# A change to a kernel

A Trainium2 kernel in Tile. Each change is traced through the code before it is run; then its result is given, and at the end why.

## The inputs

From the reference program:

~~~python
D_MODEL = 2048
BATCH = 1
SEQ = 256
DEPTH = 1
DEC_BATCH = 1
DEC_SEQ = 32
PAST_LEN = 256
CHUNK = 64
MIX_WIDTH = D_MODEL
GLA_WIDTH = MIX_WIDTH // 2
FOX_WIDTH = MIX_WIDTH - GLA_WIDTH
GLA_HEADS = 4
GLA_DV = GLA_WIDTH // GLA_HEADS
GLA_DK = GLA_DV // 2
GLA_RANK = 16
GLA_TAU = 16.0
FOX_HD = 128
FOX_HEADS = FOX_WIDTH // FOX_HD
FOX_QBLK = 128
D_FF = 4 * D_MODEL
EPS = 1e-6
PROJ_SIZES = (GLA_HEADS * GLA_DK, GLA_HEADS * GLA_DK, GLA_WIDTH, GLA_RANK, GLA_WIDTH,
              FOX_WIDTH, FOX_WIDTH, FOX_WIDTH, FOX_HEADS)
PROJ_WIDTH = 2 * GLA_HEADS * GLA_DK + 2 * GLA_WIDTH + GLA_RANK + 3 * FOX_WIDTH + FOX_HEADS
kernel_name = "hymba_gla_fox_stream_step"
_drawn_inputs = setup_inputs
def setup_inputs(seed: int = 0) -> dict:
    key = jax.random.key(seed)
    ks = jax.random.split(key, 20)
    def nrm(k, shape, scale=1.0):
        return jax.random.normal(k, shape, jnp.float32) * scale
    def gain(k, shape):
        return 1.0 + 0.05 * jax.random.normal(k, shape, jnp.float32)
    return {
        "x_prompt": nrm(ks[0], (BATCH, SEQ, D_MODEL)),
        "x_sample": nrm(ks[1], (DEC_BATCH, DEC_SEQ, D_MODEL)),
        "cache_fox_k": nrm(ks[2], (DEPTH, DEC_BATCH, PAST_LEN, FOX_HEADS, FOX_HD)),
        "cache_fox_v": nrm(ks[3], (DEPTH, DEC_BATCH, PAST_LEN, FOX_HEADS, FOX_HD)),
        "cache_fox_logf": jax.nn.log_sigmoid(nrm(ks[4], (DEPTH, DEC_BATCH, PAST_LEN, FOX_HEADS)) + 2.0),
        "state_gla": nrm(ks[5], (DEPTH, DEC_BATCH, GLA_HEADS, GLA_DK, GLA_DV), 0.5),
        "g_mix_pre": gain(ks[6], (DEPTH, D_MODEL)),
        "w_in": nrm(ks[7], (DEPTH, D_MODEL, PROJ_WIDTH), D_MODEL ** -0.5),
        "w_gla_gate_up": nrm(ks[8], (DEPTH, GLA_RANK, GLA_HEADS * GLA_DK), GLA_RANK ** -0.5),
        "b_gla_gate": nrm(ks[9], (DEPTH, GLA_HEADS * GLA_DK), 0.1),
        "b_fox_f": nrm(ks[10], (DEPTH, FOX_HEADS), 0.1),
        "g_gla_onorm": gain(ks[11], (DEPTH, GLA_WIDTH)),
        "w_out": nrm(ks[12], (DEPTH, MIX_WIDTH, D_MODEL), MIX_WIDTH ** -0.5),
        "g_mix_post": gain(ks[13], (DEPTH, D_MODEL)),
        "g_mlp_pre": gain(ks[14], (DEPTH, D_MODEL)),
        "w_mlp_up": nrm(ks[15], (DEPTH, D_MODEL, D_FF), D_MODEL ** -0.5),
        "w_mlp_down": nrm(ks[16], (DEPTH, D_FF, D_MODEL), D_FF ** -0.5),
        "g_mlp_post": gain(ks[17], (DEPTH, D_MODEL)),
    }
def setup_inputs(seed=0):
    import zlib
    import numpy as np
    out = dict(_drawn_inputs(seed))
    spreads = {}
    factors = {}
    for name, (base, spread) in spreads.items():
        noise = np.random.default_rng([zlib.crc32(name.encode()), seed]).standard_normal(out[name].shape)
        drawn = base * np.exp(spread * noise) if base else spread * noise
        out[name] = __import__('jax').numpy.asarray(drawn.astype(out[name].dtype))
    for name, factor in factors.items():
        out[name] = (out[name] * factor).astype(out[name].dtype)
    return out
~~~

## The kernel

This version passes the check below. Parts that the changes do not touch are left out, as marked.

~~~python
from collections import deque
from contextlib import ExitStack, nullcontext
import concourse.bass as bass
import concourse.tile as tile
from concourse import bass_utils, mybir
from concourse._compat import with_exitstack
F32 = mybir.dt.float32
F32R = mybir.dt.float32r
I32 = mybir.dt.int32
AF = mybir.ActivationFunctionType
ALU = mybir.AluOpType
AX = mybir.AxisListType
P = 128
D = 2048
KT = D // P
SEQ = 256
DEC = 32
PAST = 256
T = SEQ + DEC
CHUNK = 64
GH, DK, DV = 4, 128, 256
RANK = 16
TAU = 16.0
FH, HD = 8, 128
DFF = 4 * D
EPS = 1e-6
NEG = 1e30
C_QG, C_KG, C_VG, C_LR, C_RG, C_QF, C_KF, C_VF, C_FL = 0, 512, 1024, 2048, 2064, 3088, 4112, 5136, 6160
FL0 = 96
CW = 512
WARM = 8
LEAD = 4
VECTORS = (("pre", 16), ("post", 16), ("mpre", 16), ("mpost", 16), ("on", 8), ("bg", 4))
KP = 2
NO = CW // P
NP = KT // KP
@with_exitstack
def hymba_step(
    ctx: ExitStack,
    tc: tile.TileContext,
    x_prompt, x_sample, x_t, vectors, w_small, b_fox, cache_kt, cache_v, cache_logft, state_gla,
    w_in, w_gate_up, w_out, w_up, w_down,
    y_prompt, y_sample, fk_t, fv_p, fl_t, st_p, fv_s, st_s,
):
    nc = tc.nc
    V, S, G, PE = nc.vector, nc.scalar, nc.gpsimd, nc.tensor
    const = ctx.enter_context(tc.tile_pool(name="const", bufs=1))
    actp = ctx.enter_context(tc.tile_pool(name="actp", bufs=1))
    resp = ctx.enter_context(tc.tile_pool(name="resp", bufs=1))
    wst = ctx.enter_context(tc.tile_pool(name="wst", bufs=4))
    wsp = ctx.enter_context(tc.tile_pool(name="wsp", bufs=4))
    dram = ctx.enter_context(tc.tile_pool(name="dram", bufs=1, space=bass.MemoryType.DRAM))
    ps = ctx.enter_context(tc.tile_pool(name="ps", bufs=4, space=bass.MemoryType.PSUM))
    with tc.high_priority():
        S.preload_act_table_set("natural_log_exp_and_others")
    def soon(offset=400):
        return tc.high_priority(offset=min(offset, tc.cur_priority))
    def accum():
        return ps.tile([P, 512], F32, name="acc", tag="acc", bufs=4)
    def aux():
        return ps.tile([P, 512], F32, name="aux", tag="aux", bufs=4)
    ones = const.tile([P, P], F32, name="ones")
    ones_r = const.tile([P, P], F32R, name="ones_r")
    eps_t = const.tile([P, 1], F32, name="eps_t")
    ident = const.tile([P, P], F32, name="ident")
    with tc.high_priority():
        V.memset(ones, 1.0)
        V.memset(ones_r.bitcast(F32), 1.0)
        V.memset(eps_t, EPS)
# ... lines 70 to 76 left out
    vec = const.tile([P, r0], F32, name="vec")
    def vcol(nm, k):
        return vec[:, rows[nm] + k:rows[nm] + k + 1]
    chunks = []
    low_first = [p for p in range(NP)]
    high_first = low_first[NP // 2:] + low_first[:NP // 2]
    Wi = w_in[0]
    z_order = [("qg", 0, C_QG), ("kg", 0, C_KG), ("vg", 0, C_VG), ("vg", 1, C_VG + CW)]
    for g in range(2):
        z_order += [("qf", g, C_QF + g * CW), ("kf", g, C_KF + g * CW), ("vf", g, C_VF + g * CW)]
    z_order += [("rg", 0, C_RG), ("rg", 1, C_RG + CW)]
    for nm, i, c0 in z_order:
        chunks.append((Wi[:, c0:c0 + CW], high_first if (nm, i) == ("rg", 1) else low_first))
    nz = len(z_order)
    NC = D // CW
    for j in range(NC):
        chunks.append((w_out[0][:, j * CW:(j + 1) * CW], high_first))
    NB = DFF // D
    for b in range(NB):
        for j in range(NC):
            chunks.append((w_up[0][:, b * D + j * CW:b * D + (j + 1) * CW], low_first))
        for j in range(NC):
            chunks.append((w_down[0][b * D:(b + 1) * D, j * CW:(j + 1) * CW], low_first))
    staged, sent, ready, held = {}, {}, {}, {}
    def stage(i):
        if i >= NP * len(chunks) or i in staged:
            return
        src, order = chunks[i // NP]
        k0 = order[i % NP] * KP
        st = wst.tile([P, KP, CW], F32, name="wstage", tag="wstage")
        n = 1 if i == 0 else KP
        with soon() if i >= NP else nullcontext():
            for a in range(0, KP, n):
                sent[i] = nc.sync.dma_start(out=st[:, a:a + n, :], in_=src[(k0 + a) * P:(k0 + a + n) * P, :]
                                            .rearrange("(k p) c -> p k c", p=P))
        staged[i] = st
    def split(i):
        if i >= NP * len(chunks) or i in ready:
            return
        stage(i)
        st = staged[i]
        hi = wsp.tile([P, KP, CW], F32R, name="whi", tag="whi")
        lo = wsp.tile([P, KP, CW], F32R, name="wlo", tag="wlo")
        with ExitStack() as when:
            if i >= NP:
                when.enter_context(soon())
            if i in held:
                for ins in held[i]:
                    when.enter_context(tc.issue_after(ins))
            n = 1 if i == 0 else KP
            for a in range(0, KP, n):
                for ins in held.get((i, a), ()):
                    when.enter_context(tc.issue_after(ins))
                S.copy(out=hi[:, a:a + n, :], in_=st[:, a:a + n, :])
                V.tensor_tensor(out=lo[:, a:a + n, :], in0=st[:, a:a + n, :], in1=hi[:, a:a + n, :].bitcast(F32),
                                op=ALU.subtract)
        ready[i] = hi, lo
    background = deque()
    def tick(n=1):
        for _ in range(n):
            for _ in range(len(background)):
                g = background.popleft()
                r = next(g, None)
                if r is not None:
                    background.append(g)
                if r is not False:
                    break
    def drain():
        while background:
            tick()
    def gemm(ci, a_hi, a_lo, steps=1, ahead=2, own=0, done=None, then={}):
        accs = [accum() for _ in range(NO)]
        def products(p, o):
            hi, lo = ready[ci * NP + p]
            sl, out = slice(o * P, (o + 1) * P), accs[o][:, 0:T]
            for kk in range(KP):
                k = chunks[ci][1][p] * KP + kk
                PE.matmul(out=out, lhsT=hi[:, kk, sl], rhs=a_hi[k], start=(p == 0 and kk == 0), stop=False)
                PE.matmul(out=out, lhsT=hi[:, kk, sl], rhs=a_lo[k], start=False, stop=False)
                PE.matmul(out=out, lhsT=lo[:, kk, sl], rhs=a_hi[k], start=False,
                          stop=(p == NP - 1 and kk == KP - 1))
        for p in range(NP - own):
            i = ci * NP + p
            split(i)
            for n in range(1, ahead + 1):
                stage(i + n + 1)
                if ahead == 2 or p + n < NP + 2:
                    split(i + n)
            for o in range(NO):
                products(p, o)
            if p in then:
                background.append(then[p]())
            tick(steps)
        for p in range(NP - own, NP):
            split(ci * NP + p)
        for o in range(NO if own else 0):
            for p in range(NP - own, NP):
                products(p, o)
            done(o, accs[o])
        return accs
    def act_tiles():
        hi = [actp.tile([P, T], F32R, name=f"ah{k}", tag=f"ah{k}") for k in range(KT)]
        lo = [actp.tile([P, T], F32R, name=f"al{k}", tag=f"al{k}") for k in range(KT)]
        return hi, lo
    def rstd(tile_, ms, n, out):
        v, r, t = tile_(), tile_(), tile_()
        S.activation(out=r, in_=ms, func=AF.Ln, scale=1.0 / n, bias=eps_t)
        V.tensor_scalar(out=v, in0=ms, scalar1=1.0 / n, scalar2=EPS, op0=ALU.mult, op1=ALU.add)
        S.activation(out=r, in_=r, func=AF.Exp, scale=-0.5)
        V.scalar_tensor_tensor(out=t, in0=r, scalar=-0.5, in1=v, op0=ALU.mult, op1=ALU.mult)
        V.tensor_tensor(out=t, in0=t, in1=r, op=ALU.mult)
        V.scalar_tensor_tensor(out=out, in0=t, scalar=1.5, in1=r, op0=ALU.add, op1=ALU.mult)
    def tok_tile():
        return const.tile([P, 3], F32, name="tok", tag="tok", bufs=4)
    def broadcast_tokens(r, out):
        for t in range(3):
            n = P if t < 2 else DEC
            PE.matmul(out=out[:, t * P:t * P + n], lhsT=r[0:n, t:t + 1].broadcast_to([n, P]), rhs=ident[0:n, 0:n],
                      start=True, stop=True)
    def token_sums(pn, parts):
        for i, sq in enumerate(parts):
            last = i == len(parts) - 1
            with ExitStack() as high:
                if not last:
                    high.enter_context(soon())
                PE.matmul(out=pn[:, 0:1], lhsT=sq[:, 0:P], rhs=ones[:, 0:1], start=(i == 0), stop=False)
                for c in range(4):
                    PE.matmul(out=pn[32 * c:32 * c + DEC, 2:3], lhsT=sq[:, SEQ:T], rhs=ones[:, 0:1],
                              start=False, stop=False)
                mm = PE.matmul(out=pn[:, 1:2], lhsT=sq[:, P:SEQ], rhs=ones[:, 0:1], start=False, stop=last)
        return mm
    csc = dram.tile([FH, SEQ + PAST + DEC], F32, name="csc")
    xT2 = [resp.tile([P, 2, T], F32, name=f"xT{k}", tag=f"r{k}") for k in range(KT // 2)]
    xT = [xT2[k // 2][:, k % 2, :] for k in range(KT)]
    rstd0 = const.tile([P, T], F32, name="rstd0")
    with ExitStack() as zc:
        zp = zc.enter_context(tc.tile_pool(name="zp", bufs=1))
        def t288():
            return zp.tile([P, T], F32, name="t288", tag="t288", bufs=13)
        def t384():
            return fox["pool"].tile([P, 384], F32, name="t384", tag="t384", bufs=4)
        h_hi, h_lo = act_tiles()
        xc = ExitStack()
        xin = xc.enter_context(tc.tile_pool(name="xin", bufs=1))
        xs = xin.tile([DEC, D], F32, name="xs")
        xn = [xin.tile([P, 2, CW], F32, name=f"xn{q}") for q in range(4)]
        def x_pair(i):
            nc.sync.dma_start(out=xT2[i], in_=x_t[:, 2 * i:2 * i + 2, :])
        with tc.high_priority():
            S.dma_start(out=xT[0], in_=x_t[:, 0, :])
            S.dma_start(out=vec, in_=vectors)
            stage(0)
            nc.sync.dma_start(out=xT[1], in_=x_t[:, 1, :])
            for i in range(1, 4):
                x_pair(i)
                stage(i)
            x_pair(4)
        ssq = xin.tile([P, 3, 4], F32, name="ssq")
        V.memset(ssq, 0.0)
        junk = xin.tile([P, 512], F32, name="junk", tag="junk")
        def warm_up(n):
            w = aux()
            for _ in range(n):
                PE.matmul(out=w[:, 0:P], lhsT=ones, rhs=ones, start=True, stop=True)
        warm_up(WARM)
        def x_tiles():
            hi = None
            for k in range(KT):
                if k % 2 == 0 and k >= 10:
                    x_pair(k // 2)
                g = vcol("pre", k)
                with tc.issue_after(hi.ins) if k else nullcontext():
                    hi = S.activation(out=h_hi[k], in_=xT[k], func=AF.Copy, scale=g)
                V.scalar_tensor_tensor(out=h_lo[k], in0=xT[k], scalar=g, in1=h_hi[k].bitcast(F32),
                                       op0=ALU.mult, op1=ALU.subtract)
                held[(0, 1) if k == 0 else (k // 2, 0)] = [hi.ins]
                if k == 0:
                    split(0)
                yield True
        def sums():
            for q in range(4):
                cs = slice(q * CW, (q + 1) * CW)
                with tc.issue_after(sent[5 + q].ins):
                    nc.sync.dma_start(out=xn[q], in_=x_prompt[0][:, cs].rearrange("(t p) c -> p t c", p=P))
                    if q == 0:
                        nc.sync.dma_start(out=xs, in_=x_sample[0])
                yield True
            for q in range(4):
                for t in range(2):
                    S.activation(out=junk, in_=xn[q][:, t, :], func=AF.Square, accum_out=ssq[:, t, q:q + 1])
                S.activation(out=junk[0:DEC, :], in_=xs[:, q * CW:(q + 1) * CW], func=AF.Square,
                             accum_out=ssq[0:DEC, 2, q:q + 1])
                yield True
        background.append(x_tiles())
        tick(LEAD)
        def input_norm():
            ms = tok_tile()
            V.tensor_reduce(out=ms, in_=ssq, axis=AX.X, op=ALU.add)
            r = tok_tile()
            rstd(tok_tile, ms, D, r)
            pb = aux()
            broadcast_tokens(r, pb)
            V.tensor_copy(out=rstd0, in_=pb[:, 0:T])
        def evac(acc, scale=1.0):
            z = zp.tile([P, T], F32, name="zt", tag="zt", bufs=22)
            with soon():
                V.scalar_tensor_tensor(out=z, in0=acc[:, 0:T], scalar=scale, in1=rstd0, op0=ALU.mult, op1=ALU.mult)
            return z
        z = {}
        accs = gemm(0, h_hi, h_lo, 2, then={5: sums})
        drain()
        input_norm()
        z["qg", 0] = [evac(a) for a in accs]
        xc.close()
        glc = ExitStack()
        glp = glc.enter_context(tc.tile_pool(name="glp", bufs=1))
        def o_tile(k, name="oT"):
            return zp.tile([P, T], F32, name=f"{name}{k}", tag=f"oT{k}")
        oT = [o_tile(k) for k in range(8)]
        wsm = zp.tile([P, KT, RANK + FH], F32, name="wsm")
        bfx = zp.tile([P, 1], F32, name="bfx")
        cl = zp.tile([P, PAST], F32, name="cl")
        with nc.allow_non_contiguous_dma(reason="narrow columns"), tc.issue_after(sent[NP].ins):
            nc.sync.dma_start(out=wsm, in_=w_small)
            nc.sync.dma_start(out=bfx[FL0:FL0 + FH, :], in_=b_fox.rearrange("o h -> h o"))
            nc.sync.dma_start(out=cl[FL0:FL0 + FH, :], in_=cache_logft)
        pick = zp.tile([P, P], F32, name="pick")
        G.memset(pick, 0.0)
        for at, c0, n in ((0, 0, RANK), (32, 0, RANK), (64, 0, RANK), (FL0, RANK, FH)):
            for q in range(4):
                G.tensor_tensor(out=pick[:, at:at + n], in0=pick[:, at:at + n],
                                in1=ident[:, 32 * q + c0:32 * q + c0 + n], op=ALU.add)
        wgu = glp.tile([P, GH * DK], F32, name="wgu")
        wgr = glp.tile([P, GH * DK], F32R, name="wgr")
        G.memset(wgr.bitcast(F32), 0.0)
        for q in (0, 32, 64):
            S.dma_start(out=wgu[q:q + RANK, :], in_=w_gate_up[0])
            S.copy(out=wgr[q:q + RANK, :], in_=wgu[q:q + RANK, :])
        V.tensor_tensor(out=wgr[32:32 + RANK, :], in0=wgu[32:32 + RANK, :], in1=wgr[32:32 + RANK, :].bitcast(F32),
                        op=ALU.subtract)
        am = glp.tile([P, P], F32, name="am")
        G.memset(am, 1.0)
        G.affine_select(out=am, in_=am, compare_op=ALU.is_ge, fill=0.0, base=0, pattern=[[1, P]],
                        channel_multiplier=-1)
        G.memset(am[0:CHUNK, CHUNK:P], 0.0)
        smask = glp.tile([P, T], F32, name="smask")
        G.memset(smask, 1.0)
        for n in range(5):
            G.memset(smask[:, n * CHUNK:n * CHUNK + 1], 0.0)
        att_t = [glp.tile([P, 3, P], F32, name=f"att{i}") for i in range(GH)]
        ats_t = [glp.tile([DEC, DEC], F32, name=f"ats{i}") for i in range(GH)]
        for i in range(GH):
            G.memset(att_t[i], 0.0)
            G.memset(ats_t[i], 0.0)
        zr = glp.tile([P, T], F32R, name="zr")
        G.memset(zr.bitcast(F32), 0.0)
        def log_sigmoid(out, in_, bias, n0, n1, w, pool_t):
            e, u, l = pool_t(), pool_t(), pool_t()
            sl = (slice(n0, n1), slice(0, w))
            S.activation(out=e[sl], in_=in_, func=AF.Abs, bias=bias)
            S.activation(out=e[sl], in_=e[sl], func=AF.Exp, scale=-1.0)
            V.tensor_scalar(out=u[sl], in0=e[sl], scalar1=1.0, scalar2=None, op0=ALU.add)
            S.activation(out=l[sl], in_=u[sl], func=AF.Ln)
            V.scalar_tensor_tensor(out=u[sl], in0=u[sl], scalar=-1.0, in1=e[sl], op0=ALU.add, op1=ALU.subtract)
            V.tensor_tensor(out=l[sl], in0=l[sl], in1=u[sl], op=ALU.subtract)
            V.tensor_scalar(out=u[sl], in0=in_, scalar1=bias, scalar2=0.0, op0=ALU.add, op1=ALU.min)
            V.tensor_tensor(out=out, in0=u[sl], in1=l[sl], op=ALU.subtract)
        FL = slice(FL0, FL0 + FH)
        lf = zp.tile([P, T], F32, name="lf")
        cc = zp.tile([P, SEQ + PAST + DEC], F32, name="cc")
        cq = zp.tile([P, 2, FH], F32, name="cq")
        cqs = zp.tile([P, 2], F32, name="cqs")
        cS = zp.tile([P, 2, PAST + DEC], F32, name="cS")
        def small_tile():
            wr = wsp.tile([P, KT, 32], F32, name="wr", tag="whi")
            G.memset(wr, 0.0)
            V.tensor_tensor(out=wr[:, :, 0:RANK + FH], in0=wsm,
                            in1=vec[:, 0:KT].unsqueeze(2).broadcast_to([P, KT, RANK + FH]), op=ALU.mult)
            acc = aux()
            for k in range(KT):
                q = 32 * (k % 4)
                PE.matmul(out=acc[q:q + 32, 0:T], lhsT=wr[:, k, :], rhs=xT[k], start=(k < 4), stop=(k >= KT - 4))
            zq = t288()
            V.tensor_tensor(out=zq, in0=acc[:, 0:T], in1=rstd0, op=ALU.mult)
            zs = aux()
            PE.matmul(out=zs[:, 0:T], lhsT=pick, rhs=zq, start=True, stop=True)
            for q in (0, 32):
                S.copy(out=zr[q:q + RANK, :], in_=zs[q:q + RANK, 0:T])
            rs = slice(64, 64 + RANK)
            S.copy(out=zr[rs, :], in_=zs[rs, 0:T])
            V.tensor_tensor(out=zr[rs, :], in0=zs[rs, 0:T], in1=zr[rs, :].bitcast(F32), op=ALU.subtract)
            log_sigmoid(lf[FL, :], zs[FL, 0:T], bfx[FL, :], FL0, FL0 + FH, T, t288)
            G.dma_start(out=fl_t, in_=lf[FL, :])
            on = t288()
            V.memset(on, 1.0)
            V.tensor_tensor_scan(out=cc[FL, 0:SEQ], data0=on[FL, 0:SEQ], data1=lf[FL, 0:SEQ], initial=0.0,
                                 op0=ALU.mult, op1=ALU.add)
            V.tensor_tensor_scan(out=cc[FL, SEQ:SEQ + PAST], data0=on[FL, 0:PAST], data1=cl[FL, 0:PAST],
                                 initial=0.0, op0=ALU.mult, op1=ALU.add)
            V.tensor_tensor_scan(out=cc[FL, SEQ + PAST:], data0=on[FL, 0:DEC], data1=lf[FL, SEQ:T],
                                 initial=cc[FL, SEQ + PAST - 1:SEQ + PAST], op0=ALU.mult, op1=ALU.add)
            G.dma_start(out=csc, in_=cc[FL, :])
            pq = aux()
# ... lines 380 to 382 left out
            for g in range(2):
                for h in range(4):
                    hp = slice(32 * h, 32 * h + DEC)
                    row = csc[4 * g + h:4 * g + h + 1, :]
                    G.dma_start(out=cS[hp, g, :], in_=row[:, SEQ:].broadcast_to([DEC, PAST + DEC]))
                    with nc.allow_non_contiguous_dma(reason="a column"):
                        G.dma_start(out=cqs[hp, g:g + 1], in_=row[:, SEQ + PAST:].rearrange("o q -> q o"))
            for h in range(4):
                hp = slice(32 * h, 32 * h + DEC)
                G.affine_select(out=cS[hp, :, PAST:], in_=cS[hp, :, PAST:], compare_op=ALU.is_ge, fill=NEG, base=0,
                                pattern=[[0, 2], [-1, DEC]], channel_multiplier=1)
        def to_tokens(src, dst):
            pt = aux()
            for t in range(3):
                n = P if t < 2 else DEC
                PE.transpose(out=pt[0:n, t * P:(t + 1) * P], in_=src[:, t * P:t * P + n], identity=ident)
            S.copy(out=dst[:, 0:2, :], in_=pt[:, 0:2 * P].rearrange("p (t c) -> p t c", c=P))
            S.copy(out=dst[0:DEC, 2, :], in_=pt[0:DEC, 2 * P:3 * P])
        def gla_head(h):
            pg = aux()
            PE.matmul(out=pg[:, 0:T], lhsT=wgr[:, h * DK:(h + 1) * DK], rhs=zr, start=True, stop=True)
            qT, kT = z["qg", 0][h], z["kg", 0][h]
            b = t288()
            log_sigmoid(b, pg[:, 0:T], vcol("bg", h), 0, P, T, t288)
            V.tensor_tensor_scan(out=b, data0=smask, data1=b, initial=0.0, op0=ALU.mult, op1=ALU.add)
            e1, e2, e3 = t288(), o_tile(8 + h, "ki"), o_tile(12 + h, "ke")
            bl = b[:, 0:SEQ].rearrange("p (n c) -> p n c", c=CHUNK)
            G.tensor_tensor(out=e3[:, 0:SEQ].rearrange("p (n c) -> p n c", c=CHUNK),
                            in0=bl[:, :, CHUNK - 1:CHUNK].broadcast_to([P, 4, CHUNK]), in1=bl, op=ALU.subtract)
            G.tensor_tensor(out=e3[:, SEQ:T], in0=b[:, T - 1:T].broadcast_to([P, DEC]), in1=b[:, SEQ:T],
                            op=ALU.subtract)
            S.activation(out=e1, in_=b, func=AF.Exp, scale=1.0 / TAU)
            S.activation(out=e2, in_=b, func=AF.Exp, scale=-1.0 / TAU)
            S.activation(out=e3, in_=e3, func=AF.Exp, scale=1.0 / TAU)
            dec = glp.tile([P, 5], F32, name="dec", tag="dec", bufs=GH)
            G.tensor_copy(out=dec[:, 0:4], in_=e1[:, CHUNK - 1:SEQ:CHUNK])
            G.tensor_copy(out=dec[:, 4:5], in_=e1[:, T - 1:T])
            qi, ki, ke = t288(), e2, e3
            V.scalar_tensor_tensor(out=qi, in0=qT, scalar=DK ** -0.5, in1=e1, op0=ALU.mult, op1=ALU.mult)
            V.tensor_tensor(out=ki, in0=kT, in1=e2, op=ALU.mult)
            G.tensor_tensor(out=ke, in0=kT, in1=e3, op=ALU.mult)
            yield True
            c0, c1, c2, c3 = (slice(n * CHUNK, (n + 1) * CHUNK) for n in range(4))
            kd = glp.tile([P, 2 * CHUNK], F32, name="kd", tag="kd", bufs=2)
            kp, q3 = kd[:, 0:CHUNK], kd[:, CHUNK:]
            V.tensor_scalar_mul(out=kp, in0=ke[:, c0], scalar1=dec[:, 1:2])
            V.tensor_scalar_mul(out=q3, in0=qi[:, c3], scalar1=dec[:, 2:3])
            kf = glp.tile([P, T], F32, name="kf", tag="kf", bufs=2)
            G.tensor_tensor(out=dec[:, 2:3], in0=dec[:, 2:3], in1=dec[:, 3:4], op=ALU.mult)
            G.tensor_scalar_mul(out=kf[:, c0], in0=kp, scalar1=dec[:, 2:3])
            G.tensor_scalar_mul(out=kf[:, c1], in0=ke[:, c1], scalar1=dec[:, 2:3])
            G.tensor_scalar_mul(out=kf[:, c2], in0=ke[:, c2], scalar1=dec[:, 3:4])
            G.tensor_copy(out=kf[:, 3 * CHUNK:T], in_=ke[:, 3 * CHUNK:T])
            pa = aux()
            for t in range(3):
                n = P if t < 2 else DEC
                sl = slice(t * P, t * P + n)
                PE.matmul(out=pa[0:n, sl], lhsT=ki[:, sl], rhs=qi[:, sl], start=True, stop=True)
            at, ats = att_t[h], ats_t[h]
            V.copy_predicated(out=at[:, 0:3:2, :], mask=am.bitcast(I32).unsqueeze(1).broadcast_to([P, 2, P]),
                              data=pa[:, 0:SEQ].rearrange("p (t c) -> p t c", c=P))
            V.copy_predicated(out=ats, mask=am[0:DEC, 0:DEC].bitcast(I32), data=pa[0:DEC, SEQ:T])
            px = aux()
            lower, upper = slice(0, CHUNK), slice(CHUNK, P)
            for rows_, cols, keys, queries in (
                (lower, c0, kp, qi[:, c2]), (upper, c0, ke[:, c1], qi[:, c2]),
                (lower, c1, kp, q3), (upper, c1, ke[:, c1], q3),
                (lower, c2, ke[:, c0], qi[:, c1]), (lower, c3, ke[:, c2], qi[:, c3]),
            ):
                PE.matmul(out=px[rows_, cols], lhsT=keys, rhs=queries, start=True, stop=True)
            S.copy(out=at[:, 1, :], in_=px[:, 0:P])
            S.copy(out=at[lower, 0:3:2, upper], in_=px[lower, P:SEQ].rearrange("p (t c) -> p t c", c=CHUNK))
            kN = glp.tile([P, 3, DK], F32, name="kNg", tag="kNg", bufs=GH)
            to_tokens(kf, kN)
            s_in = glp.tile([P, DV], F32, name="s_in", tag="s_in", bufs=GH)
            S.dma_start(out=s_in, in_=state_gla[0, 0, h])
            yield True
            while ("vg", h // 2) not in z:
                yield False
            vN = glp.tile([P, 3, DV], F32, name="vNg", tag="vNg", bufs=2)
            for j in range(2):
                to_tokens(z["vg", h // 2][2 * (h % 2) + j], vN[:, :, j * P:(j + 1) * P])
            yield True
            pk = aux()
            for t in range(2):
                PE.matmul(out=pk[:, 0:DV], lhsT=kN[:, t, :], rhs=vN[:, t, :], start=(t == 0), stop=(t == 1))
            PE.matmul(out=pk[:, DV:], lhsT=kN[0:DEC, 2, :], rhs=vN[0:DEC, 2, :], start=True, stop=True)
            fin = [glp.tile([P, DV], F32, name="gst", tag="gst", bufs=3) for _ in range(2)]
            S.copy(out=fin[0], in_=pk[:, 0:DV])
            V.scalar_tensor_tensor(out=fin[1], in0=s_in, scalar=dec[:, 4:5], in1=pk[:, DV:], op0=ALU.mult, op1=ALU.add)
            G.dma_start(out=st_p[0, 0, h], in_=fin[0])
            G.dma_start(out=st_s[0, 0, h], in_=fin[1])
            yield True
            sq = [t288(), t288()]
            for j in range(2):
                o = aux()
                vs = slice(j * P, (j + 1) * P)
                PE.matmul(out=o[:, 0:SEQ], lhsT=vN[:, 0, vs], rhs=at[:, 0:2, :], start=True, stop=False)
                PE.matmul(out=o[:, P:SEQ], lhsT=vN[:, 1, vs], rhs=at[:, 2, :], start=False, stop=False)
                PE.matmul(out=o[:, SEQ:T], lhsT=vN[0:DEC, 2, vs], rhs=ats, start=False, stop=False)
                PE.matmul(out=o[:, SEQ:T], lhsT=s_in[:, vs], rhs=qi[:, SEQ:T], start=False, stop=True)
                S.activation(out=sq[j], in_=o[:, 0:T], func=AF.Square)
                V.tensor_copy(out=oT[2 * h + j], in_=o[:, 0:T])
            G.tensor_tensor(out=sq[0], in0=sq[0], in1=sq[1], op=ALU.add)
            yield True
            pn = aux()
            hi, lo = (zp.tile([P, T], F32R, name="sqr", tag="t288", bufs=13) for _ in range(2))
            S.copy(out=hi, in_=sq[0])
            V.tensor_tensor(out=lo, in0=sq[0], in1=hi.bitcast(F32), op=ALU.subtract)
            PE.matmul(out=pn[:, 0:T], lhsT=ones_r, rhs=hi, start=True, stop=False)
            PE.matmul(out=pn[:, 0:T], lhsT=ones_r, rhs=lo, start=False, stop=True)
            r = t288()
            rstd(t288, pn[:, 0:T], DV, r)
            for j in range(2):
                k = 2 * h + j
                V.scalar_tensor_tensor(out=oT[k], in0=oT[k], scalar=vcol("on", k), in1=r,
                                       op0=ALU.mult, op1=ALU.mult)
            yield True
        fox = {}
        def fox_group(g):
            hs = slice(4 * g * HD, (4 * g + 4) * HD)
            kc = fox["pool"].tile([P, 4, PAST + DEC], F32, name="kc", tag="kc")
            vc = fox["pool"].tile([P, 2, 4 * HD], F32, name="vc", tag="vc")
            S.dma_start(out=kc[:, :, 0:PAST], in_=cache_kt[4 * g:4 * g + 4].rearrange("h d s -> d h s"))
            S.dma_start(out=vc, in_=cache_v[0, 0].rearrange("(t p) h d -> p t (h d)", p=P)[:, :, hs])
            cP = fox["pool"].tile([P, 4, SEQ], F32, name="cP", tag="cP")
            G.dma_start(out=cP, in_=csc[4 * g:4 * g + 4, 0:SEQ].unsqueeze(0).broadcast_to([P, 4, SEQ]))
            cD = fox["pool"].tile([P, 4, P], F32, name="cD", tag="cD")
# ... lines 511 to 513 left out
            vN = fox["pool"].tile([P, 3, 4 * HD], F32, name="vN", tag="vN")
            fox.update(kc=kc, vc=vc, cP=cP, cD=cD, vN=vN, heads=0)
        def fox_head(g, j):
            h = 4 * g + j
            qT, kT = z["qf", g][j], z["kf", g][j]
            hs = slice(j * HD, (j + 1) * HD)
            vN = fox["vN"][:, :, hs]
            cP, cD = fox["cP"], fox["cD"]
# ... lines 522 to 525 left out
            mx = zp.tile([P, 2], F32, name="mx", tag="mx", bufs=3)
            sm = zp.tile([P, 2], F32, name="sm", tag="sm", bufs=3)
            pT = t384()
            blocks = ((slice(0, P), cD), (slice(P, P + SEQ), cP))
            for i, (bs, ck) in enumerate(blocks):
                V.scalar_tensor_tensor(out=s[:, bs], in0=pa[:, bs], scalar=cq[:, i, h:h + 1], in1=ck[:, j, :],
                                       op0=ALU.add, op1=ALU.subtract)
                V.tensor_reduce(out=mx[:, i:i + 1], in_=s[:, bs], axis=AX.X, op=ALU.max, negate=True)
                S.activation(out=s[:, bs], in_=s[:, bs], func=AF.Exp, bias=mx[:, i:i + 1],
                             accum_out=sm[:, i:i + 1])
            V.reciprocal(out=sm, in_=sm)
            for i, (bs, _) in enumerate(blocks):
                G.tensor_scalar_mul(out=s[:, bs], in0=s[:, bs], scalar1=sm[:, i:i + 1])
            G.dma_start(out=fk_t[h], in_=kT)
            yield True
            pp = aux()
            for i in range(3):
                PE.transpose(out=pp[:, i * P:(i + 1) * P], in_=s[:, i * P:(i + 1) * P], identity=ident)
            V.tensor_copy(out=pT, in_=pp[:, 0:384])
            yield True
            while ("vf", g) not in z:
                yield False
            to_tokens(z["vf", g][j], vN)
            fox["heads"] += 1
            yield True
            po = aux()
            PE.matmul(out=po[:, 0:SEQ], lhsT=vN[:, 0, :], rhs=pT[:, 0:SEQ], start=True, stop=False)
            PE.matmul(out=po[:, P:SEQ], lhsT=vN[:, 1, :], rhs=pT[:, SEQ:384], start=False, stop=True)
            S.copy(out=oT[8 + h][:, 0:SEQ], in_=po[:, 0:SEQ])
            yield True
        def fox_sample(g):
            keys = fox["kc"]
            for j in range(4):
                S.copy(out=keys[:, j, PAST:], in_=z["kf", g][j][:, SEQ:T])
                yield True
            ps_ = aux()
            for j in range(4):
                PE.matmul(out=ps_[32 * j:32 * j + DEC, 0:T], lhsT=z["qf", g][j][:, SEQ:T], rhs=keys[:, j, :],
                          start=True, stop=True)
            s = t288()
            mx = zp.tile([P, 1], F32, name="mxs", tag="mxs", bufs=2)
            sm = zp.tile([P, 1], F32, name="sms", tag="sms", bufs=2)
            V.scalar_tensor_tensor(out=s, in0=ps_[:, 0:T], scalar=cqs[:, g:g + 1], in1=cS[:, g, :],
                                   op0=ALU.add, op1=ALU.subtract)
            V.tensor_reduce(out=mx, in_=s, axis=AX.X, op=ALU.max, negate=True)
            S.activation(out=s, in_=s, func=AF.Exp, bias=mx, accum_out=sm)
            V.reciprocal(out=sm, in_=sm)
            V.tensor_scalar_mul(out=s, in0=s, scalar1=sm)
            yield True
            pp = aux()
            for t in range(3):
                n = P if t < 2 else DEC
                PE.transpose(out=pp[0:n, t * P:(t + 1) * P], in_=s[:, t * P:t * P + n], identity=ident)
            pT = t384()
            V.tensor_copy(out=pT[:, 0:2 * P], in_=pp[:, 0:2 * P])
            V.tensor_copy(out=pT[0:DEC, 2 * P:384], in_=pp[0:DEC, 2 * P:384])
            yield True
            while fox["heads"] < 4:
                yield False
            po = aux()
            for t in range(3):
                for j in range(4):
                    hs = slice(j * HD, (j + 1) * HD)
                    os_ = slice(32 * j, 32 * j + DEC)
                    rows_, values = (slice(0, P), fox["vc"][:, t, hs]) if t < 2 else (slice(0, DEC), fox["vN"][0:DEC, 2, hs])
                    PE.matmul(out=po[os_, 0:HD], lhsT=pT[rows_, t * P + 32 * j:t * P + 32 * j + DEC], rhs=values,
                              start=(t == 0), stop=(t == 2))
            oN = t288()
            S.copy(out=oN[:, 0:HD], in_=po[:, 0:HD])
            PE.transpose(out=po[:, HD:2 * HD], in_=oN[:, 0:HD], identity=ident)
            for j in range(4):
                S.copy(out=oT[8 + 4 * g + j][:, SEQ:T], in_=po[:, HD + 32 * j:HD + 32 * j + DEC])
            hd = slice(4 * g, 4 * g + 4)
            src = fox["vN"]
            for t in range(2):
                G.dma_start(out=fv_p[0, 0, t * P:(t + 1) * P, hd, :],
                            in_=src[:, t, :].rearrange("p (h d) -> p h d", d=HD))
            G.dma_start(out=fv_s[0, 0, :, hd, :], in_=src[0:DEC, 2, :].rearrange("p (h d) -> p h d", d=HD))
            yield True
        def out_gate(k, acc):
            r = evac(acc)
            e = t288()
            S.activation(out=e, in_=r, func=AF.Exp, scale=-1.0)
            V.tensor_scalar(out=e, in0=e, scalar1=1.0, scalar2=None, op0=ALU.add)
            V.reciprocal(out=e, in_=e)
            G.tensor_tensor(out=r, in0=r, in1=oT[k], op=ALU.mult)
            V.tensor_tensor(out=oT[k], in0=r, in1=e, op=ALU.mult)
        rgs = []
        for ci in range(1, nz):
# ... lines 615 to 620 left out
            if nm == "rg" and i == 1:
                drain()
            accs = gemm(ci, h_hi, h_lo, 2 if ci >= nz - 2 else 1)
            if nm == "rg":
                rgs.append(accs)
                if i == 0:
                    for o in range(NO):
                        out_gate(o, accs[o])
                continue
            z[nm, i] = [evac(a, HD ** -0.5 if nm == "qf" else 1.0) for a in accs]
            if nm == "kg":
                small_tile()
                background.extend(gla_head(h) for h in range(GH))
            if nm == "kf" and i == 0:
                drain()
                glc.close()
                oT += [o_tile(k) for k in range(8, KT)]
                fox["pool"] = zc.enter_context(tc.tile_pool(name="fxp", bufs=1))
        o_hi, o_lo = act_tiles()
        def split_o(ks):
            for k in ks:
                S.copy(out=o_hi[k], in_=oT[k])
                V.tensor_tensor(out=o_lo[k], in0=oT[k], in1=o_hi[k].bitcast(F32), op=ALU.subtract)
        split_o(list(range(8, KT)) + list(range(NO)))
        for o in range(NO):
            out_gate(NO + o, rgs[1][o])
            split_o([NO + o])
    mp = ctx.enter_context(tc.tile_pool(name="mp", bufs=1))
    def tmp():
        return mp.tile([P, T], F32, name="tmp", tag="tmp", bufs=8)
    def add_square(total, src, first):
        if first:
            S.activation(out=total, in_=src, func=AF.Square)
        else:
            q = tmp()
            S.activation(out=q, in_=src, func=AF.Square)
            G.tensor_tensor(out=total, in0=total, in1=q, op=ALU.add)
    def square(src):
        q = tmp()
        S.activation(out=q, in_=src, func=AF.Square)
        return q
    xN = [mp.tile([P, w], F32, name=f"xN{t}", tag=f"n{t}") for t, w in enumerate((D, D, D // 4))]
    yN = [mp.tile([P, w], F32, name=f"yN{t}") for t, w in enumerate((D, D, D // 4))]
    for t in range(2):
        G.dma_start(out=xN[t], in_=x_prompt[0, t * P:(t + 1) * P, :])
    def by_tile(src, o):
        return src.rearrange("t (j o c) -> o t j c", o=NO, c=P)[o]
    for o in range(NO):
        G.dma_start(out=xN[2][32 * o:32 * o + DEC, :].rearrange("t (j c) -> t j c", c=P), in_=by_tile(x_sample[0], o))
    yT = [mp.tile([P, T], F32, name=f"yT{k}", tag=f"y{k}") for k in range(KT)]
    sac1 = mp.tile([P, T], F32, name="sac1", tag="sac", bufs=2)
    last = []
    for j in range(NC):
        accs = gemm(nz + j, o_hi, o_lo, ahead=2 if j < NC - 1 else 3)
# ... lines 675 to 690 left out
        V.tensor_scalar_mul(out=yT[k], in0=accs[o][:, 0:T], scalar1=vcol("post", k))
# ... lines 692 to 695 left out
    def turn(c, t, py):
        for o in range(NO):
            PE.transpose(out=py[:, o * P:(o + 1) * P], in_=yT[NO * c + o][:, t * P:(t + 1) * P], identity=ident)
# ... lines 699 to 701 left out
        py = accum() if i < NO else aux()
# ... lines 703 to 709 left out
    sac2 = mp.tile([P, T], F32, name="sac2", tag="sac", bufs=2)
    order = {}
    turned = None
    def mlp_input(k):
        nonlocal turned
        y = mp.tile([P, T], F32, name=f"y{k}", tag=f"uh{k}")
# ... lines 716 to 731 left out
    def mlp_inputs():
        for k in range(4, KT, 2):
            mlp_input(k)
            mlp_input(k + 1)
            for n in range(k - 4, k - 2):
                add_square(sac2, ys[n], n == 0)
            yield True
        for n in range(KT - 4, KT):
            add_square(sac2, ys[n], n == 0)
        yield True
# ... lines 742 to 748 left out
    r2 = mp.tile([P, T], F32, name="r2")
    def mlp_norm():
        pn = aux()
        PE.matmul(out=pn[:, 0:T], lhsT=ones, rhs=sac2, start=True, stop=True)
        rstd(tmp, pn[:, 0:T], D, r2)
# ... lines 754 to 765 left out
        py = aux()
# ... lines 767 to 771 left out
        V.scalar_tensor_tensor(out=yN[2], in0=py, scalar=rt1[:, 2:3], in1=xN[2], op0=ALU.mult, op1=ALU.add)
# ... lines 773 to 775 left out
    for b in range(NB):
        u_hi = [mp.tile([P, T], F32R, name=f"uh{k}", tag=f"uh{k}") for k in range(KT)]
        ul2 = [resp.tile([P, 2, T], F32R, name=f"ul{k}", tag=f"r{k}") for k in range(KT // 2)]
        u_lo = [ul2[k // 2][:, k % 2, :] for k in range(KT)]
        for j in range(NC):
# ... lines 781 to 785 left out
            for o in range(NO):
                k = NO * j + o
                t = mp.tile([P, T], F32, name="ev", tag="ev", bufs=4)
# ... lines 789 to 798 left out
        if b == 0:
            dT = [mp.tile([P, T], F32, name=f"dT{k}", tag=f"y{k}") for k in range(KT)]
        if b == NB - 1:
            sac3 = mp.tile([P, T], F32, name="sac3", tag="sac", bufs=2)
            dN = [mp.tile([P, D], F32, name=f"dN{t}", tag=f"n{t}") for t in range(2)]
            psm = aux()
            last = []
        def take(k, acc):
            if b == 0:
                V.tensor_copy(out=dT[k], in_=acc[:, 0:T])
            else:
                V.tensor_tensor(out=dT[k], in0=acc[:, 0:T], in1=dT[k], op=ALU.add)
# ... lines 811 to 816 left out
    def gained(k):
        dg = tmp()
        V.tensor_scalar_mul(out=dg, in0=dT[k], scalar1=vcol("mpost", k))
        return dg
    def turn_out(j, dgs, pd, tiles):
        for o in tiles:
            for t in range(2):
                turn = PE.transpose(out=pd[t][:, o * P:(o + 1) * P], in_=dgs[o][:, t * P:(t + 1) * P], identity=ident)
        return turn
    def turn_sample(j, dgs, behind):
        with tc.issue_after(behind.ins):
            for o in range(NO):
                PE.matmul(out=psm[32 * o:32 * o + DEC, j * P:(j + 1) * P], lhsT=dgs[o][:, SEQ:T], rhs=ident,
                          start=True, stop=True)
    for j in range(NC - 1):
        accs = gemm(ci, u_hi, u_lo)
# ... lines 833 to 842 left out
    def last_tile(o, acc):
        k = KT - NO + o
        take(k, acc)
        q = square(dT[k])
        if o < NO - 1:
            V.tensor_tensor(out=sac3, in0=sac3, in1=q, op=ALU.add)
        else:
            last.append(q)
        dgs.append(gained(k))
        if 0 < o < NO - 1:
            turn_out(NC - 1, dgs, pd, [o - 1])
    gemm(ci, u_hi, u_lo, own=4, done=last_tile)
# ... lines 855 to 861 left out
    def finish(eng, t, src, c):
        r = rt3[:, t:t + 1]
        y = yN[t][:, c * CW:(c + 1) * CW]
        if eng is V:
            V.scalar_tensor_tensor(out=y, in0=src, scalar=r, in1=y, op0=ALU.mult, op1=ALU.add)
        else:
            S.activation(out=src, in_=src, func=AF.Copy, scale=r)
            G.tensor_tensor(out=y, in0=src, in1=y, op=ALU.add)
    def store(t, c, n):
        cs = slice(c * CW, (c + n) * CW)
        nc.sync.dma_start(out=y_prompt[0, t * P:(t + 1) * P, cs], in_=yN[t][:, cs])
    def dcol(t, c):
        return dN[t][:, c * CW:(c + 1) * CW]
# ... lines 875 to 887 left out
        S.dma_start(out=by_tile(y_sample[0], o), in_=yN[2][32 * o:32 * o + DEC, :].rearrange("t (j c) -> t j c", c=P))
# ... lines 889 to 893 left out
    def tiles(a):
        return a.reshape(KT, P, -1).transpose(1, 0, 2)
# ... lines 896 to 911 left out
_OUTS = [(1, SEQ, D), (1, DEC, D), (FH, HD, T), (1, 1, SEQ, FH, HD), (FH, T), (1, 1, GH, DK, DV),
         (1, 1, DEC, FH, HD), (1, 1, GH, DK, DV)]
def kernel(**inputs):
# ... lines 915 to 920 left out
    for name, a in laid_out({n: _np.asarray(a) for n, a in inputs.items()}).items():
        a = _np.ascontiguousarray(a)
        arrays[f"in_{name}_dram"] = a
        args.append(nc.dram_tensor(f"in_{name}_dram", a.shape, mybir.dt.from_np(a.dtype), kind="ExternalInput").ap())
    for i, shape in enumerate(_OUTS):
        args.append(nc.dram_tensor(f"out_{i}_dram", shape, F32, kind="ExternalOutput").ap())
# ... lines 927 to 933 left out
~~~

## The check

Each version is built for the chip and then run in the instruction-level simulator with its race detector on. The run must end, and the outputs must be finite and agree with the reference within bounds. A version can fail by a data race, a semaphore race, a deadlock, NaN or inf, wrong values, a read of memory that it has not written, or a refusal by the build. The simulator fills memory that was never written with NaN and refuses most reads of bytes that still belong to an earlier tile. Tile gives a tile its slot at its first write; tiles of one tag take their slots in the order in which the code first writes them, while other ready work may be reordered; a deadlock over slots is found when the kernel is built.

## Change 1, to the kernel above

~~~diff
--- before.py
+++ after.py
@@ -216,24 +216,17 @@
         def t384():
             return fox["pool"].tile([P, 384], F32, name="t384", tag="t384", bufs=4)
         h_hi, h_lo = act_tiles()
-        xc = ExitStack()
-        xin = xc.enter_context(tc.tile_pool(name="xin", bufs=1))
-        xs = xin.tile([DEC, D], F32, name="xs")
-        xn = [xin.tile([P, 2, CW], F32, name=f"xn{q}") for q in range(4)]
         def x_pair(i):
             nc.sync.dma_start(out=xT2[i], in_=x_t[:, 2 * i:2 * i + 2, :])
         with tc.high_priority():
+            S.dma_start(out=vec, in_=vectors)
             S.dma_start(out=xT[0], in_=x_t[:, 0, :])
-            S.dma_start(out=vec, in_=vectors)
             stage(0)
             nc.sync.dma_start(out=xT[1], in_=x_t[:, 1, :])
             for i in range(1, 4):
                 x_pair(i)
                 stage(i)
             x_pair(4)
-        ssq = xin.tile([P, 3, 4], F32, name="ssq")
-        V.memset(ssq, 0.0)
-        junk = xin.tile([P, 512], F32, name="junk", tag="junk")
         def warm_up(n):
             w = aux()
             for _ in range(n):
@@ -253,41 +246,31 @@
                 if k == 0:
                     split(0)
                 yield True
+        ssq = t288()
         def sums():
-            for q in range(4):
-                cs = slice(q * CW, (q + 1) * CW)
-                with tc.issue_after(sent[5 + q].ins):
-                    nc.sync.dma_start(out=xn[q], in_=x_prompt[0][:, cs].rearrange("(t p) c -> p t c", p=P))
-                    if q == 0:
-                        nc.sync.dma_start(out=xs, in_=x_sample[0])
-                yield True
-            for q in range(4):
-                for t in range(2):
-                    S.activation(out=junk, in_=xn[q][:, t, :], func=AF.Square, accum_out=ssq[:, t, q:q + 1])
-                S.activation(out=junk[0:DEC, :], in_=xs[:, q * CW:(q + 1) * CW], func=AF.Square,
-                             accum_out=ssq[0:DEC, 2, q:q + 1])
-                yield True
+            for k in range(KT):
+                q = t288() if k else ssq
+                S.activation(out=q, in_=xT[k], func=AF.Square)
+                if k:
+                    G.tensor_tensor(out=ssq, in0=ssq, in1=q, op=ALU.add)
+                if k % 4 == 3:
+                    yield True
         background.append(x_tiles())
         tick(LEAD)
         def input_norm():
-            ms = tok_tile()
-            V.tensor_reduce(out=ms, in_=ssq, axis=AX.X, op=ALU.add)
-            r = tok_tile()
-            rstd(tok_tile, ms, D, r)
             pb = aux()
-            broadcast_tokens(r, pb)
-            V.tensor_copy(out=rstd0, in_=pb[:, 0:T])
+            PE.matmul(out=pb[:, 0:T], lhsT=ones, rhs=ssq, start=True, stop=True)
+            rstd(t288, pb[:, 0:T], D, rstd0)
         def evac(acc, scale=1.0):
             z = zp.tile([P, T], F32, name="zt", tag="zt", bufs=22)
             with soon():
                 V.scalar_tensor_tensor(out=z, in0=acc[:, 0:T], scalar=scale, in1=rstd0, op0=ALU.mult, op1=ALU.mult)
             return z
         z = {}
-        accs = gemm(0, h_hi, h_lo, 2, then={5: sums})
+        accs = gemm(0, h_hi, h_lo, 2, then={6: sums})
         drain()
         input_norm()
         z["qg", 0] = [evac(a) for a in accs]
-        xc.close()
         glc = ExitStack()
         glp = glc.enter_context(tc.tile_pool(name="glp", bufs=1))
         def o_tile(k, name="oT"):
@@ -310,7 +293,8 @@
         wgr = glp.tile([P, GH * DK], F32R, name="wgr")
         G.memset(wgr.bitcast(F32), 0.0)
         for q in (0, 32, 64):
-            S.dma_start(out=wgu[q:q + RANK, :], in_=w_gate_up[0])
+            with tc.issue_after(sent[NP].ins):
+                S.dma_start(out=wgu[q:q + RANK, :], in_=w_gate_up[0])
             S.copy(out=wgr[q:q + RANK, :], in_=wgu[q:q + RANK, :])
         V.tensor_tensor(out=wgr[32:32 + RANK, :], in0=wgu[32:32 + RANK, :], in1=wgr[32:32 + RANK, :].bitcast(F32),
                         op=ALU.subtract)
@@ -455,7 +439,8 @@
             kN = glp.tile([P, 3, DK], F32, name="kNg", tag="kNg", bufs=GH)
             to_tokens(kf, kN)
             s_in = glp.tile([P, DV], F32, name="s_in", tag="s_in", bufs=GH)
-            S.dma_start(out=s_in, in_=state_gla[0, 0, h])
+            with tc.issue_after(sent[2 * NP].ins):
+                S.dma_start(out=s_in, in_=state_gla[0, 0, h])
             yield True
             while ("vg", h // 2) not in z:
                 yield False
~~~

### Trace

1. The hunks in order, with what each one alters.
 - Pool `xin` goes, with `xs`, `xn`, `ssq` [P,3,4], its memset, and `junk`. The `vec` DMA on the ACT queue is traced before the `xT[0]` DMA.
 - `ssq` becomes a [P,288] F32 tile of tag `t288` (13 slots). `sums()` squares `xT[k]` on ScalarE and adds on GpSimd.
 - `input_norm` becomes one fp32 matmul `ones` x `ssq` into an `aux` bank, then `rstd(t288, pb[:, 0:T], D, rstd0)`.
 - `then={5: sums}` becomes `{6: sums}`, and `xc.close()` goes.
 - The `wgu` DMAs get `issue_after(sent[NP].ins)`, and the `s_in` DMA gets `issue_after(sent[2 * NP].ins)`.

2. Swapped DMAs. `vec` and `xT[0]` have different destinations. The first reader of both is `S.activation(out=h_hi[k], in_=xT[k], ..., scale=g)`, which depends on both tiles. The Trainium skill's DMA page says DMAs on one queue complete in no fixed order, so only the completion waits matter. Tile makes one for each tile read, whichever DMA is issued first.

3. Is every `xT[k]` written before `sums` reads it in program order? `tick(LEAD)` runs x_tiles for k=0..3. Each p then ticks twice: p=0 gives k=4,5; p=3 gives 10,11; p=5 gives 14,15. The DMAs for pairs 5, 6 and 7 are traced inside x_tiles at k=10, 12 and 14; pairs 1 to 4 come from the head, and `xT[0]` and `xT[1]` from their own DMAs. At p=6 `sums` is appended behind x_tiles. Tick 1 pops x_tiles, which returns None; `if r is not False: break` ends that tick. Tick 2 runs sums for k=0..3. p=7 gives 4..7 and 8..11. `drain()` gives 12..15 and the end. Every read of `xT` is traced after its DMA, so each is a tracked read after write.

4. Does `gemm(0)` still find its operands? p needs k=2p and 2p+1. Before p=0, k=0..3 exist; before p=7, k=15 exists from p=5. The move from 5 to 6 delays only `sums`, and x_tiles keeps its two steps per p. `sent[5 + q]` is no longer read, so no key of `sent` is missing there.

5. Who writes `ssq` first? At k=0 `q = t288() if k else ssq` takes `ssq`, and Square writes all [P,288]. No memset is needed: partitions 0..127 and columns 0..287 are all covered by `xT[0]`, itself a full [P,T] slice. k=1..15 each write a fresh q and add it in place. The GpSimd add has both inputs and its output in SBUF, fp32, which is legal. Successive adds touch the same partitions per core, and Tile orders them through the dependency on `ssq`.

6. Can the 13 slots of `t288` lock up? `ssq` holds one from k=0 to the matmul. The q tiles number 15, and each frees its slot once its GpSimd add is done. q12 is the thirteenth tile after `ssq` is counted, and q13 needs a free slot. Tile allocates from a free pool, so q13 can take the slot of q1, whose add depends only on `ssq` and q1. It need not take the slot of `ssq`. `rstd` then asks for three more (r, v, t); by then q tiles are drained by adds that wait on nothing later. First writes in order are ssq, q1..q15, r, v, t, so nothing earlier waits on a later tile.

7. The matmul. `lhsT=ones` is [128,128], `rhs=ssq` is [128,288]; the output row is 288 x 4 = 1152 bytes, within a 2 KiB bank. `start=True` overwrites the columns it writes. `ones` is written by `V.memset(ones, 1.0)` before. `aux()` has 4 banks, and the only earlier aux tile is that of `warm_up`, whose matmuls wait for nothing but `ones`. Every output row m holds the sum over partitions, so with 16 k tiles it is the sum over 2048 features for each token, broadcast to all partitions.

8. Values. `rstd` does Ln(ms/D + eps), Exp(-0.5 ·), then r(1.5 - 0.5 v r²) into `out`. With v = ms/2048 + 1e-6 this is the token's rsqrt, exactly what the old tensor_reduce and `broadcast_tokens` produced. Token order: the columns of `xT` are those `gemm` multiplies, so column t of `rstd0` scales column t of `acc`, and no prompt or sample permutation can slip in. `eps_t` is [P,1] for 128 partitions.

9. Could ScalarE's Ln and VectorE's `tensor_scalar` read the bank `pb` at once? The Trainium skill's PSUM page says two such reads in one bank and quadrant collide. Tile's bank tracker serializes any same-bank pair of two engines within a tensor, and `pb` is one tensor; that orders them. Each instruction has one PSUM input.

10. Is `rstd0` complete before `evac`? Its writer is the last line of `rstd`, traced before `z["qg", 0]`; `evac` under `soon()` may move up but keeps its read after write. The acc slots of gemm(1) wait on `evac`, which waits on `rstd0`, which waits on gemm(0)'s background work alone. The chain ends.

11. Removed pool. `xin` held 8192 (`xs`) + 16384 (`xn`) + 2048 (`junk`) + a small `ssq`. `glp` now opens with nothing ahead of it in that region, and the stack order zp, glp, close, fxp stays well nested. Space only falls. No printed line after it names `xs`, `xn`, `junk` or `xc`. The later reads of `x_prompt` and `x_sample` go to `xN`.

12. `issue_after(sent[NP].ins)`: does key 8 exist? At p=7 of gemm(0), `stage(i + n + 1)` reaches 9 and 10, so yes. `sent[16]`: gla_head generators start after gemm(1), which has staged up to 18. The s_in line runs on the second step of a head, later still. The anchor is on the sync queue and these DMAs are on ScalarE's; the edge is described only for instructions on the anchor's engine, so none may arise. If one did, it would point backwards in the trace: weight stage 8 or 16 waits on splits 4 or 12, which need neither `wgu` nor `s_in`. No cycle in either case, and the data waits for `S.copy(out=wgr...)` and the readers of `s_in` are unchanged.

13. Unprinted parts of small_tile and the host layout decide nothing here: the new code reads only `xT`, `ones` and `eps_t`. Nothing found fails. The riskiest new access is the long-lived `ssq` in the 13-slot ring crossed by 15 q tiles; `G.tensor_tensor(out=ssq, in0=ssq, in1=q, op=ALU.add)` frees each q, and slots come from a free pool. The forecast is a pass.

Verdict before the run: it passes the check (chance of passing: 91 in 100).

### Result

The version passed the check.

## Why change 1 passed

A near version read memory that it had not written, or went out of bounds:

~~~text
RuntimeError: Attempt to read data for sbuf tensor ah15_116 (id: 35) accessed memory that's uninitialized
~~~

From that version to this one:

~~~diff
--- before.py
+++ after.py
@@ -268,5 +268,5 @@
             return z
         z = {}
-        accs = gemm(0, h_hi, h_lo, 2, then={4: sums})
+        accs = gemm(0, h_hi, h_lo, 2, then={6: sums})
         drain()
         input_norm()
@@ -294,5 +294,6 @@
         G.memset(wgr.bitcast(F32), 0.0)
         for q in (0, 32, 64):
-            S.dma_start(out=wgu[q:q + RANK, :], in_=w_gate_up[0])
+            with tc.issue_after(sent[NP].ins):
+                S.dma_start(out=wgu[q:q + RANK, :], in_=w_gate_up[0])
             S.copy(out=wgr[q:q + RANK, :], in_=wgu[q:q + RANK, :])
         V.tensor_tensor(out=wgr[32:32 + RANK, :], in0=wgu[32:32 + RANK, :], in1=wgr[32:32 + RANK, :].bitcast(F32),
@@ -439,5 +440,6 @@
             to_tokens(kf, kN)
             s_in = glp.tile([P, DV], F32, name="s_in", tag="s_in", bufs=GH)
-            S.dma_start(out=s_in, in_=state_gla[0, 0, h])
+            with tc.issue_after(sent[2 * NP].ins):
+                S.dma_start(out=s_in, in_=state_gla[0, 0, h])
             yield True
             while ("vg", h // 2) not in z:
~~~

The tightest place is the sharing of ticks in `gemm(0, h_hi, h_lo, 2, then={6: sums})`. The products of p read `h_hi` and `h_lo` for k=2p and 2p+1, so p=7 needs k=15. The `products` calls only read those tiles, and `split` handles weight tiles alone; Tile cannot order a read behind a write that is traced later.

`tick(LEAD)` makes k=0..3, and each p then gives two ticks. With `sums` appended at 6, x_tiles is alone in `background` through p=5 and writes 12,13 at p=4 and 14,15 at p=5, before p=7 reads them.

The near version has `then={4: sums}`. Each p from 4 on then splits its ticks between the two generators: k=12 at p=4, k=13 at p=5, k=14 at p=6. The products of p=7 read `a_hi[15]`, tile `ah15`, before x_tiles has run k=15. The message names `ah15_116` as uninitialized, which fits this count exactly. The two other differing hunks only add `issue_after` around DMAs and write no `ah` tile.

The rule comes from the code (append, then `tick(steps)`, round robin) and from the message. The new `ssq` needs no memset: the first Square writes all of it, and the later adds and the `ones` matmul follow it as tracked dependencies.

On a chip. No chip run of this version is shown, and a pass in the simulator leaves that open.

The trace in hindsight. The forecast was right. Steps 3 and 4 decided it, by counting that k=14,15 fall at p=5, before p=7. Step 4 is false in "delays only `sums`" and "x_tiles keeps its two steps per p": with `{5: sums}` p=5 gave k=14 and one `sums` step, and k=15 came at p=6, so the move to 6 also brings k=15 one p earlier. It did not work out that the append point controls whether `ah15` exists in time; that is the real margin, since 5 leaves it just met and 4 breaks it. The pass settles for the simulator the doubts about the 13 `t288` slots, the `sent` keys and the read of `pb`. Step 13 set unprinted lines aside without resting on them.

To carry over. When a generator is added to a round-robin background queue inside a loop that consumes another generator's tiles, recount by hand the trip on which each tile is written against the trip that first reads it, the last tile above all.
